# A change to a kernel

A Trainium2 kernel in raw Bass. Each change is traced through the code before it is run; then its result is given, and at the end why.

## The inputs

From the reference program:

~~~python
D_MODEL = 1024
BATCH = 1
SEQ = 512
DEPTH = 1
N_META = 16
CHUNK = 64
N_PAD = CHUNK - N_META
GLA_HEADS = 4
GLA_DK = 128
GLA_DV = 256
GLA_KEY = GLA_HEADS * GLA_DK
GLA_VAL = GLA_HEADS * GLA_DV
GATE_RANK = 16
GATE_TAU = 16.0
SSM_WIDTH = D_MODEL
SSM_GROUP = 16
SSM_GROUPS = SSM_WIDTH // SSM_GROUP
SSM_STATE = 64
D_FF = 4 * D_MODEL
EPS = 1e-6
Q_END = GLA_KEY
K_END = Q_END + GLA_KEY
V_END = K_END + GLA_VAL
R_END = V_END + GLA_VAL
A_END = R_END + GATE_RANK
U_END = A_END + SSM_WIDTH
G1_END = U_END + D_MODEL
IN_WIDTH = G1_END + D_MODEL
N_HEADS = 8
QK_NOPE_DIM = 64
QK_ROPE_DIM = 32
V_HEAD_DIM = 64
Q_LORA_RANK = 384
KV_LORA_RANK = 256
ROPE_BASE = 10000.0
Q_BLOCK = 128
QK_DIM = QK_NOPE_DIM + QK_ROPE_DIM
ATTN_WIDTH = N_HEADS * V_HEAD_DIM
CONV_CHANNELS = 512
CONV_KERNEL = 31
N_GROUPS = 4
EXPERTS_PER_GROUP = 8
TOP_K_IN_GROUP = 2
D_EXPERT = 128
IN_COLS = Q_LORA_RANK + KV_LORA_RANK + QK_ROPE_DIM + 2 * CONV_CHANNELS + 2 * D_MODEL
def setup_inputs(seed=0):
    out = dict(first_inputs(seed))
    for name, value in second_inputs(seed + 1).items():
        if name != "x":
            out[name + "_2"] = value
    return out
def setup_inputs(seed=0):
    import zlib
    import numpy as np
    out = dict(_drawn_inputs(seed))
    spreads = {}
    factors = {'a_re': 8.0,
     'b_re': 3.301,
     'b_im': 3.365,
     'c_re': 3.314,
     'c_im': 3.359,
     'b_glu': 4.515,
     'ada_b_2': 5.447,
     'norm1_g_2': 8.0,
     'norm2_g_2': 8.0,
     'q_norm_g_2': 8.0,
     'w_uq_2': 4.716,
     'kv_norm_g_2': 8.0,
     'conv_b_2': 8.0,
     'conv_ln_g_2': 8.0,
     'conv_ln_b_2': 8.0,
     'router_group_b_2': 8.0,
     'router_expert_b_2': 8.0,
     'final_norm_g_2': 2.754}
    for name, (base, spread) in spreads.items():
        noise = np.random.default_rng([zlib.crc32(name.encode()), seed]).standard_normal(out[name].shape)
        drawn = base * np.exp(spread * noise) if base else spread * noise
        out[name] = __import__('jax').numpy.asarray(drawn.astype(out[name].dtype))
    for name, factor in factors.items():
        out[name] = (out[name] * factor).astype(out[name].dtype)
    return out
~~~

## The kernel

This version passes the check below. Parts that the changes do not touch are left out, as marked.

~~~python
from contextlib import ExitStack
import math
import numpy as np
import concourse.bass as bass
from concourse import mybir
F32 = mybir.dt.float32
I32 = mybir.dt.int32
U32 = mybir.dt.uint32
F32R = mybir.dt.float32r
BF16 = mybir.dt.bfloat16
ALU = mybir.AluOpType
ACT = mybir.ActivationFunctionType
# ... lines 13 to 63 left out
ROW = 1024 + 8
# ... lines 65 to 79 left out
    def sig(self, *names):
        self.n += 1
        for name in names:
            self.table[name] = (self.sem, self.n)
        return self.sem, 1
    def own(self):
        return self.sem, self.n
    def end(self, *name):
        self.table[name] = (self.sem, self.n)
    def wait_ge(self, sem, value):
        if value > self.met.get(sem.name, 0):
            self.g.wait_ge(sem, value)
            self.met[sem.name] = value
class Banks:
    def __init__(self, banks):
        self.banks, self.place = banks, {}
# ... lines 96 to 100 left out
        before = self.tenant.get(i)
# ... lines 102 to 110 left out
    def at(self, *tile):
        return self.banks[self.place[tile]][:, :]
def program(nc, W, wmoe, mcst, vecs, cst, xT, wal, wgu, bc, rw, posr, posc, xslot, yslot, prep, bbar, ushuf, yshuf, out):
    ctx = ExitStack()
    with ctx:
        MUL, ADD, SUB, MAX = ALU.mult, ALU.add, ALU.subtract, ALU.max
        def semaphore(name):
            return ctx.enter_context(nc.semaphore(name))
        pe_done, act_done, dve_done, pool_done = [semaphore(n) for n in ("pe_done", "act_done", "dve_done", "pool_done")]
        ring_landed = [semaphore(f"ring_landed{i}") for i in range(RING)]
        slot_landed = [semaphore(f"slot_landed{i}") for i in range(RING + 3)]
        block_landed = [semaphore(f"block_landed{i}") for i in range(2)]
# ... lines 123 to 141 left out
        def at(*name):
            if not counted:
                return values.get(name, (pe_done, 0))
            return values[name]
# ... lines 146 to 149 left out
        banks = Banks([ctx.enter_context(nc.psum_tensor(f"bank{i}", [128, 512], F32)) for i in range(8)])
# ... lines 151 to 177 left out
        zt = tile("zeros", 36376, ROW)
# ... lines 179 to 184 left out
        dc, S, SC = tile("chunk_decay", 4288, 2, 9), tile("gla_state", 33808, 8, 256), tile("gla_scores", 35856, 2, 512)
# ... lines 186 to 191 left out
        own = tile("own_group", 4744, 8)
# ... lines 193 to 234 left out
        LT, L, HT = tile("logits_t", 10688, 512), tile("logits", 11200, 4, 36), tile("h_tokens", 11344, 4, ROW)
# ... lines 236 to 238 left out
        XS = tile("block", 0, 2, ROW)
# ... lines 240 to 242 left out
        YS, PD = tile("block_out", 6160, 2, 512), tile("hidden", 7184, 2, 512)
# ... lines 244 to 268 left out
        def b16(a):
            return a.unsqueeze(2).to_broadcast([128, 32, 16])
        def bc_(a, n):
            return a.unsqueeze(2).to_broadcast([128, 4, n])
# ... lines 273 to 289 left out
        def tensor(g):
# ... lines 291 to 536 left out
            def spread_scale(name):
                b = fresh(name, "scale")
                p.wait_ge(*at("inverse", name))
                for m in range(4):
                    t = mm(b[:, 128 * m:128 * m + 128], rt4[:, m:m + 1].to_broadcast([128, 128]), ident, True, True)
                t.then_inc(*p.sig((name, "scale")))
                banks.close(name, "scale")
# ... lines 544 to 732 left out
            def pick_block():
# ... lines 734 to 743 left out
                b = fresh("shares")
                p.wait_ge(*at("token_weights"))
                for m in range(4):
                    t = mm(b[:, 0:8], OH[:, m, :], HT[:, m, 1024:ROW], m == 0, m == 3)
                t.then_inc(*p.sig(("shares",)))
                banks.close("shares")
            def turn_block(n):
                for hf in range(2):
                    b = fresh("xt", n, hf)
                    p.wait_ge(block_landed[n % 2], 16 * ((n + 1) // 2))
                    for k in range(4):
                        t = g.transpose(b[:, 128 * k:128 * k + 128], XS[:, n % 2, 512 * hf + 128 * k:512 * hf + 128 * k + 128], ident)
                    t.then_inc(*p.sig(("xt", n, hf)))
                    banks.close("xt", n, hf)
            def gate_up(n, pr, kh):
# ... lines 759 to 762 left out
                b = fresh("gu", n, pr) if kh == 0 else banks.at("gu", n, pr)
# ... lines 764 to 766 left out
                t.then_inc(*p.sig(("gu", n, pr), ("part_used", c), ("xt_read", n)))
                if kh:
                    banks.close("gu", n, pr)
            def turn_hidden(n, pr):
                b = fresh("th", n, pr)
                p.wait_ge(*at("hidden", n, pr))
# ... lines 773 to 806 left out
        def scalar(g):
            a = Tally(g, act_done, values)
            def high(n):
# ... lines 810 to 812 left out
                g.activation(wst[:, side(n), 0, :], ringt[:, n % RING, :], ACT.Copy).then_inc(*a.sig(("high", n)))
# ... lines 814 to 817 left out
            def copies(name, i, per, cuts, out_of, scale=None):
                for j in range(per * i, per * i + per):
                    for c in range(cuts):
                        a.wait_ge(*at(name, j, c))
                        b, o = banks.at(name, j, c), out_of(j, c)
                        if scale is None:
                            g.activation(o, b[:, 0:o.shape[1]], ACT.Copy).then_inc(*a.sig(("free", name, j, c), (name + "_out", j, c)))
                        else:
                            g.activation(o, b[:, 0:o.shape[1]], ACT.Copy, scale=scale).then_inc(*a.sig(("free", name, j, c), (name + "_out", j, c)))
# ... lines 827 to 830 left out
            def root(name, o, dim, w):
                b = banks.at(*name)
                a.wait_ge(*at(*name))
                g.activation(o, b[:, 0:w], ACT.Sqrt, scale=1.0 / dim, bias=eps).then_inc(*a.sig(("free", *name), ("root", *name)))
# ... lines 835 to 843 left out
            for k in range(8):
                a.wait_ge(*at("xn_value", k))
                g.activation(xnh[:, k, :], HT0[:, k, :], ACT.Copy).then_inc(*a.sig(("xn_high", k)))
            a.wait_ge(wal_landed, 16)
            g.activation(walh, walt, ACT.Copy).then_inc(*a.sig(("wal_high",)))
# ... lines 849 to 854 left out
            g.activation(rho8, mag, ACT.Exp, scale=8.0).then_inc(*a.sig(("rho8",)))
# ... lines 856 to 865 left out
            def v_out(half):
                for m in range(5):
# ... lines 868 to 870 left out
                    g.activation(o, b if m < 4 else b[0:16, :], ACT.Copy).then_inc(*a.sig(("free", "v", half, m), ("v_out", half, m)))
# ... lines 872 to 877 left out
            for h in range(4):
                a.wait_ge(*at("gate_abs", h, 1))
                g.activation(e1[:, h, :], e1[:, h, :], ACT.Exp, scale=-1.0).then_inc(*a.sig(("gate_exp", h)))
# ... lines 881 to 885 left out
            def decays(h):
# ... lines 887 to 890 left out
                g.activation(QK[:, 2 * z, :], ex0, ACT.Exp, scale=sc).then_inc(*a.sig())
                g.activation(QK[:, 2 * z + 1, :], ex0, ACT.Exp, scale=-sc).then_inc(*a.sig())
                g.activation(ex2, cs[:, 16:NT], ACT.Exp, scale=sc).then_inc(*a.sig())
                a.wait_ge(*at("out_decay", h))
                g.activation(ex1, ex1, ACT.Exp, scale=sc).then_inc(*a.sig())
                g.activation(dc[:, z, 1:9], chunks(cs[:, 16:NT])[:, :, 63], ACT.Exp, scale=sc).then_inc(*a.sig(("decayed", h)))
            def u_out(i):
# ... lines 898 to 900 left out
                for j in (2 * i, 2 * i + 1):
                    for c in range(2):
                        a.wait_ge(*at("u", j, c))
                        o = U[:, j, :, 33 * c:33 * c + 33].rearrange("p s c -> p c s")
                        g.activation(o, in_chunks(banks.at("u", j, c)[:, 0:264]), ACT.Copy).then_inc(*a.sig(("free", "u", j, c), ("u_out", j, c)))
                    a.wait_ge(*a.own())
                    g.dma_start(ushuf[j].rearrange("s p c -> p s c"), U[:, j, :, :]).then_inc(u_stored, 16)
            def gate_r(i):
                for j in (2 * i, 2 * i + 1):
# ... lines 910 to 917 left out
                    g.activation(rt[2 * z + 1], b, ACT.Copy).then_inc(*a.sig(("free", "r", j, 0), ("r_out", j)))
# ... lines 919 to 931 left out
            for h in range(4):
# ... lines 933 to 936 left out
                g.activation(kst, banks.at("kst", h).rearrange("p (a m) -> p a m", a=4), ACT.Copy).then_inc(*a.sig(("free", "kst", h)))
                a.wait_ge(*at("ksm", h))
                g.activation(ksm[0:16, :], banks.at("ksm", h)[0:16, 0:128], ACT.Copy).then_inc(*a.sig(("free", "ksm", h), ("k_meta", h)))
# ... lines 940 to 954 left out
            def spread(cb):
# ... lines 956 to 960 left out
                for k in range(2):
                    for e in range(2):
                        r = slice(64 * e, 64 * e + 64)
                        x = BB[r, k, 64 * cb:64 * cb + 64].rearrange("p (q h) -> p q h", q=4)
                        g.activation(BZ2[r, :, 128 * k + e:128 * k + e + 121:8], x, ACT.Copy, scale=1.0 - 2 * k).then_inc(*a.sig(("b_spread", cb)))
            def moduli(cb):
                if cb > 1:
                    a.wait_ge(*at("scanned", cb - 2))
                g.activation(RHO[:, cb % 2, :, 1:65], rho8[:, 4 * cb:4 * cb + 4].unsqueeze(2).to_broadcast([128, 4, 64]), ACT.Copy).then_inc(
                    *a.sig(("moduli", cb)))
            def weights_turned(cb):
                for k in range(2):
                    a.wait_ge(*at("gt", cb, k))
                    g.activation(GT[:, cb % 2, k, :], banks.at("gt", cb, k), ACT.Copy).then_inc(*a.sig(("free", "gt", cb, k), ("g_turned", cb, k)))
            def toeplitz(cb):
# ... lines 976 to 979 left out
                for k in range(8):
                    g.activation(o[:, :, k], banks.at("kt", cb)[:, 0:128], ACT.Copy, scale=own[:, k:k + 1]).then_inc(
                        *a.sig(("free", "kt", cb), ("toeplitz", cb)))
            def across_out(cb):
# ... lines 984 to 986 left out
                for e in range(2):
                    a.wait_ge(*at("across", cb, e))
                    g.activation(YA[z][:, e::2, :], banks.at("across", cb, e)[:, 0:256].rearrange("p (q c) -> p q c", q=4), ACT.Copy).then_inc(
# ... lines 990 to 992 left out
            def gelu_square(cb):
                a.wait_ge(*at("y", cb))
                g.activation(YB[cb % 2], U[:, cb, :, 2:66], ACT.Square, scale=math.sqrt(0.044715)).then_inc(*a.sig(("gelu_square", cb)))
            def gelu_sigmoid(cb):
                a.wait_ge(*at("gelu_cube", cb))
                g.activation(YB[cb % 2], YB[cb % 2], ACT.Sigmoid, scale=2 * math.sqrt(2 / math.pi)).then_inc(*a.sig(("gelu_sig", cb)))
# ... lines 999 to 1025 left out
            def mixed_high(lo):
                for k in range(lo, lo + 4):
                    g.activation(in_chunks(gh[:, k, :]), by_token(k), ACT.Copy).then_inc(*a.sig(("g_high", k)))
# ... lines 1029 to 1032 left out
            for i in range(1, 4):
# ... lines 1034 to 1038 left out
                if i == 2:
                    a.wait_ge(*at("end", "ssm", "dve"))
                    a.wait_ge(*at("r_gated", 7))
                    for k in range(8):
                        g.activation(oh[:, k, :], O[:, k, :], ACT.Copy).then_inc(*a.sig(("o_high", k)))
# ... lines 1044 to 1054 left out
            for i in range(4):
                next_high("glua", i)
                next_high("glub", i)
                for j in (2 * i, 2 * i + 1):
# ... lines 1059 to 1066 left out
                    g.activation(mh[:, j, :], SZ[:, j, :], ACT.Copy).then_inc(*a.sig(("m_high", j)))
# ... lines 1068 to 1084 left out
            def root_by_token(name):
                a.wait_ge(*at(name))
                g.activation(rt4, banks.at(name)[:, 0:4], ACT.Sqrt, scale=1.0 / 1024, bias=eps).then_inc(*a.sig(("free", name), ("root", name)))
# ... lines 1088 to 1090 left out
            for i in range(4):
# ... lines 1092 to 1094 left out
                for j in (2 * i, 2 * i + 1):
# ... lines 1096 to 1098 left out
                    g.activation(Z[:, j, :], b, ACT.Copy).then_inc(*a.sig(("free", "wo", j, 0), ("wo_out", j)))
            root_by_token("mix_post")
            a.wait_ge(*at("end", "wo", "pe"))
            for k in range(8):
                a.wait_ge(*at("ffn_pre", "x", k))
                g.activation(hh[:, k, :], X[:, k, :], ACT.Identity, scale=vec("g_ffn_pre")[:, k:k + 1]).then_inc(*a.sig(("h_high", k)))
# ... lines 1105 to 1107 left out
            for hf in range(2):
# ... lines 1109 to 1117 left out
                for i in range(8):
# ... lines 1119 to 1121 left out
                    for j in (i - 1, i):
                        if hf == 0:
                            a.wait_ge(*at("f2", 0, j))
                            g.activation(Z[:, j, :], banks.at("f2", 0, j), ACT.Copy).then_inc(*a.sig(("free", "f2", 0, j), ("f2_half", j)))
# ... lines 1126 to 1141 left out
            def conv_gate(i):
                next_high("cin", i)
                for j in (2 * i, 2 * i + 1):
                    a.wait_ge(*at("cin", j, 0))
                    b = banks.at("cin", j, 0)
                    if j < 4:
                        g.activation(CA[:, j, :], b, ACT.Copy).then_inc(*a.sig(("free", "cin", j, 0), ("cin_out", j)))
# ... lines 1149 to 1162 left out
            for i in range(3):
                next_high("lat", i)
                for j in (2 * i, 2 * i + 1):
                    if j < 5:
                        a.wait_ge(*at("lat", j, 0))
                        g.activation(LAT[:, j, :], banks.at("lat", j, 0), ACT.Copy).then_inc(*a.sig(("free", "lat", j, 0), ("lat_out", j)))
# ... lines 1169 to 1178 left out
            for name, lo, n, h in (("q_ms", 0, 3, qlh), ("kv_ms", 3, 2, kvh)):
# ... lines 1180 to 1184 left out
                for k in range(n):
                    a.wait_ge(*at("lat_value", lo + k))
                    g.activation(h[:, k, :], LAT[:, lo + k, :], ACT.Copy).then_inc(*a.sig(("lat_high", lo + k)))
# ... lines 1188 to 1194 left out
            for i in range(2):
                next_high("uq", i)
                for h in range(4 * i, 4 * i + 4):
                    a.wait_ge(*at("uq", h, 0))
                    g.activation(QH[0:64, h, :], banks.at("uq", h, 0)[0:64, :], ACT.Copy).then_inc(*a.sig(("uq_out", h)))
            next_high("kv", 0)
            for h in range(8):
                a.wait_ge(*at("kh", h))
                g.activation(KH[0:64, h, :], banks.at("kh", h)[0:64, :], ACT.Copy).then_inc(*a.sig(("free", "kh", h), ("kh_ready",)))
# ... lines 1204 to 1209 left out
            for m in range(4):
                a.wait_ge(*at("v2", m))
                g.activation(V2[:, m, :], banks.at("v2", m), ACT.Copy).then_inc(*a.sig(("free", "v2", m), ("v2_ready",)))
            a.wait_ge(*at("end", "heads", "pe"))
            for h in range(8):
                for kb in range(4):
# ... lines 1216 to 1218 left out
                    g.activation(PT[kb], banks.at("pt", h, kb), ACT.Copy).then_inc(*a.sig(("free", "pt", h, kb), ("probs_t", h)))
                if h < 7:
                    soften(h + 1)
                if h % 2:
                    a.wait_ge(*at("attended", h))
                    g.activation(ath[:, h // 2, :], banks.at("pv", h // 2), ACT.Copy).then_inc(*a.sig(("at_high", h // 2)))
# ... lines 1225 to 1236 left out
            a.wait_ge(*at("end", "attention", "pe"))
            for c in range(4):
                a.wait_ge(*at("conv_silu", c))
                g.activation(cvh[:, c, :], CO[:, c, :], ACT.Copy).then_inc(*a.sig(("cv_high", c)))
            for i in range(2):
                next_high("oa", i)
            for i in range(2):
                next_high("oc", i)
                for j in range(4 * i, 4 * i + 4):
                    a.wait_ge(*at("mixed2", j))
                    g.activation(m2h[:, j, :], GA[:, j, :], ACT.Copy).then_inc(*a.sig(("m2_high", j)))
            for i in range(4):
                if i < 3:
                    next_high("wo2", i)
                if i == 3:
                    root_table()
                for j in (2 * i, 2 * i + 1):
                    a.wait_ge(*at("x2", j))
                    square_to_add("moe_pre", j, X[:, j, :])
            a.wait_ge(*at("end", "mix2", "pe"))
            def rows_out(r, hf):
                a.wait_ge(*at("rows", r, hf))
                g.activation(ROWS[:, r, 512 * hf:512 * hf + 512], banks.at("rows", r, hf), ACT.Copy).then_inc(
                    *a.sig(("free", "rows", r, hf), ("rows_out", r)))
            rows_out(0, 0)
            rows_out(0, 1)
            root_by_token("moe_pre")
            rows_out(1, 0)
            for k in range(8):
                a.wait_ge(*at("hb_value", k))
                g.activation(HB[:, k, :], HB[:, k, :], ACT.Identity, bias=ada[3][:, k:k + 1]).then_inc(*a.sig(("hb", k)))
                if k == 1:
                    rows_out(1, 1)
            def tokens(name, o, m):
                for hf in range(2):
                    a.wait_ge(*at(name, m, hf))
                    g.activation(o[:, m, 512 * hf:512 * hf + 512], banks.at(name, m, hf), ACT.Copy).then_inc(
                        *a.sig(("free", name, m, hf), (name + "_out", m)))
            a.wait_ge(*at("end", "mix2", "dve"))
            tokens("xtk", XTK, 0)
            a.wait_ge(*a.own())
            g.activation(small[:, 40:41], eps, ACT.Exp).then_inc(*a.sig())
            for m in range(4):
                tokens("ht", HT, m)
            tokens("xtk", XTK, 1)
            a.wait_ge(*at("exp_in"))
            g.activation(RO["eg"], RO["eg"], ACT.Exp).then_inc(*a.sig())
            g.activation(RO["exx"], RO["exx"], ACT.Exp).then_inc(*a.sig(("exps",)))
            tokens("xtk", XTK, 2)
            tokens("xtk", XTK, 3)
            a.end("end", "routing", "act")
            def part(c):
                y = c % NP
                a.wait_ge(slot_landed[c % NS], 16 * (c // NS + 1))
                if c >= NP:
                    a.wait_ge(*at("part_used", c - NP))
                elif c < 2:
                    a.wait_ge(*at("used", SPL[-2 + c] if len(SPL) % 2 == 0 else SPL[-1 - c]))
                    a.wait_ge(*at("used", SPL[-1]))
                else:
                    a.wait_ge(*at("end", "routing", "pe"))
                    a.wait_ge(*at("end", "routing", "dve"))
                g.activation(parts[y][:, 0, :], slots[c % NS], ACT.Copy).then_inc(*a.sig(("part_high", c)))
            def turn_block(n):
                z = n % 2
                for hf in range(2):
                    a.wait_ge(*at("xt", n, hf))
                    if n > 1:
                        a.wait_ge(*at("xt_read", n - 2))
                    g.activation(XH[z][:, 4 * hf:4 * hf + 4, :], banks.at("xt", n, hf).rearrange("p (k m) -> p k m", k=4), ACT.Copy).then_inc(
                        *a.sig(("xt_high", n, hf)))
            def turn_hidden(n, pr):
                a.wait_ge(*at("th", n, pr))
                if n or pr > 1:
                    a.wait_ge(*at("th_read", *((n, pr - 2) if pr > 1 else (n - 1, pr + 2))))
                g.activation(TH[:, pr % 2, :], banks.at("th", n, pr)[:, 0:256], ACT.Copy).then_inc(*a.sig(("th_high", n, pr)))
            def gate(n, pr):
                d = PD[:, pr % 2, :].rearrange("p (x e m) -> p x e m", x=2, e=2)
                gu = banks.at("gu", n, pr).rearrange("p (e x m) -> p e x m", e=2, x=2)
                a.wait_ge(*at("gu", n, pr))
# ... lines 1317 to 1322 stand in the diff
                    part(upto[0])
                    upto[0] += 1
            part(0)
            part(1)
            upto[0] = 2
            turn_block(0)
            for n in range(NB):
                for pr in range(4):
                    parts_for(PLACE[n, "ex", 2 * pr])
                    before = (n, pr - 1) if pr else (n - 1, 3)
                    if pr or n:
                        turn_hidden(*before)
                    parts_for(PLACE[n, "ex", 2 * pr + 1])
                    gate(n, pr)
                    if pr or n:
                        parts_for(PLACE[before[0], "dn", before[1]])
                    if pr == 2 and n < NB - 1:
                        turn_block(n + 1)
            turn_hidden(NB - 1, 3)
            for m in range(4):
                c = ss[:, m:m + 1]
                a.wait_ge(*at("y_added", m))
                g.activation(XTK[:, m, :], HT[:, m, 0:1024], ACT.Square, accum_out=c).then_inc(*a.sig())
                a.wait_ge(*a.own())
                g.activation(c, c, ACT.Sqrt, scale=1.0 / 1024, bias=eps).then_inc(*a.sig(("y_root", m)))
        def low(t, g, n):
            t.wait_ge(*at("high", n))
            hi = wst[:, side(n), 0, :].bitcast(F32)
            g.tensor_tensor(wst[:, side(n), 1, :], ringt[:, n % RING, :], hi, SUB).then_inc(*t.sig(("low", n), ("released", n)))
        def vector(g):
            v = Tally(g, dve_done, values)
            def next_low(name, i):
                k = ORDER[UNIT[name, i]] + 1
                if k < len(SPL) and SPL[k] not in POOL_LOW:
                    low(v, g, SPL[k])
            def inverse(o, *need):
                v.wait_ge(*at(*need))
                g.reciprocal(o, o).then_inc(*v.sig(("inverse", *need)))
            def scaled(k, o, x, gain, inv, name):
                v.wait_ge(*inv)
                g.scalar_tensor_tensor(out=o, in0=x, scalar=gain, in1=rs, op0=MUL, op1=MUL).then_inc(*v.sig((name, k)))
            low(v, g, 0)
            inverse(rst[:, 512:NT], "root", "ms", 1)
            inverse(rst[:, 0:512], "root", "ms", 0)
            v.wait_ge(vecs_landed, 16)
            v.wait_ge(*v.own())
            for k in range(9):
                if k < 8:
                    v.wait_ge(x_landed[k // 2], 16)
                    g.scalar_tensor_tensor(out=HT0[:, k, :], in0=HT0[:, k, :], scalar=vec("g_mix_pre")[:, k:k + 1], in1=rst,
                                           op0=MUL, op1=MUL).then_inc(*v.sig(("xn_value", k)))
                if k % 2:
                    v.wait_ge(*at("xn_high", k - 1))
                    g.tensor_tensor(xnl[:, k - 1, :], HT0[:, k - 1, :], xnh[:, k - 1, :].bitcast(F32), SUB).then_inc(*v.sig(("xn", k - 1)))
            v.wait_ge(*at("wal_high"))
            g.tensor_tensor(wall, walt, walh.bitcast(F32), SUB).then_inc(*v.sig(("wal",)))
            def alow_out():
                for h, (lo, hi) in enumerate(HALVES):
                    v.wait_ge(*at("alow", h))
                    g.tensor_copy(alow[0:16, lo:hi], banks.at("alow", h)[0:16, 0:hi - lo]).then_inc(*v.sig(("free", "alow", h), ("a_low",)))
            def reduce_angle(r, theta, n):
                g.tensor_scalar(n, theta, 1.0 / (2 * math.pi), MAGIC, MUL, ADD).then_inc(*v.sig())
                v.wait_ge(*v.own())
                g.tensor_scalar(n, n, -MAGIC, None, ADD).then_inc(*v.sig())
                v.wait_ge(*v.own())
                g.scalar_tensor_tensor(out=r, in0=n, scalar=-C1, in1=theta, op0=MUL, op1=ADD).then_inc(*v.sig())
                v.wait_ge(*v.own())
                g.scalar_tensor_tensor(out=r, in0=n, scalar=-C2, in1=r, op0=MUL, op1=ADD).then_inc(*v.sig())
                v.wait_ge(*v.own())
                g.scalar_tensor_tensor(out=r, in0=n, scalar=-C3, in1=r, op0=MUL, op1=ADD).then_inc(*v.sig())
                v.wait_ge(*v.own())
            def product(o, x, y):
                n = o.shape[1]
                t = [tE[:, k, 0:32 * n].rearrange("p (n g) -> p n g", g=32) for k in range(4)]
                v.wait_ge(*v.own())
                g.tensor_tensor(t[0], x[:, :, 0, :], y[:, :, 0, :], MUL).then_inc(*v.sig())
                g.tensor_tensor(t[1], x[:, :, 1, :], y[:, :, 1, :], MUL).then_inc(*v.sig())
                g.tensor_tensor(t[2], x[:, :, 0, :], y[:, :, 1, :], MUL).then_inc(*v.sig())
                g.tensor_tensor(t[3], x[:, :, 1, :], y[:, :, 0, :], MUL).then_inc(*v.sig())
                v.wait_ge(*v.own())
# ... lines 1403 to 1415 left out
            def phasors(x):
                product(x[:, 2:3], x[:, 1:2], x[:, 1:2])
                product(x[:, 3:5], x[:, 1:3], x[:, 2:3].to_broadcast([128, 2, 2, 32]))
                product(x[:, 5:9], x[:, 1:5], x[:, 4:5].to_broadcast([128, 4, 2, 32]))
            def turns(cb):
# ... lines 1421 to 1424 left out
                xa = [EA[:, :, k, gs].rearrange("p a q -> p q a").unsqueeze(3).to_broadcast([128, 4, 9, 8]) for k in range(2)]
                xb = [EB[:, 0:8, k, gs].rearrange("p b q -> p q b").unsqueeze(2).to_broadcast([128, 4, 9, 8]) for k in range(2)]
# ... lines 1427 to 1434 left out
            def weights_out(cb):
                z = cb % 2
                gs = slice(4 * cb, 4 * cb + 4)
                pw = [PW[:, :, k, gs].rearrange("p j g -> p g j").unsqueeze(3).to_broadcast([128, 4, 9, 16]) for k in range(2)]
                c_r, c_i = [x[:, gs, :].unsqueeze(2).to_broadcast([128, 4, 9, 16]) for x in (cr, ci)]
# ... lines 1440 to 1503 left out
            def decays(h):
# ... lines 1505 to 1516 left out
                g.tensor_tensor(chunks(ex0), cx, cx[:, :, 32:33].to_broadcast([128, 8, 64]), SUB).then_inc(*v.sig(("in_decay", h)))
                g.tensor_tensor(chunks(ex1[:, 16:NT]), cx[:, :, 63:64].to_broadcast([128, 8, 64]), cx, SUB).then_inc(*v.sig())
                g.tensor_tensor(ex1[:, 0:16], cs[:, 15:16].to_broadcast([128, 16]), cs[:, 0:16], SUB).then_inc(*v.sig(("out_decay", h)))
            def scale(h):
# ... lines 1521 to 1579 left out
            scale(0)
            next_low("u", 0)
            weights_out(5)
            for h in range(4):
# ... lines 1584 to 1616 left out
                if h < 3:
# ... lines 1618 to 1620 left out
                    scale(h + 1)
# ... lines 1622 to 1631 left out
            def weights_in(cb):
                if cb:
                    v.wait_ge(*at("gt", cb - 1, 1))
                pw = [PW[:, 7::-1, k, 4 * cb:4 * cb + 4].rearrange("p j g -> p g j").unsqueeze(3).to_broadcast([128, 4, 8, 16])
                      for k in range(2)]
                bb = [BB[:, k, 64 * cb:64 * cb + 64].rearrange("p (g h) -> p g h", h=16).unsqueeze(2).to_broadcast([128, 4, 8, 16])
# ... lines 1638 to 1645 left out
            def scan(cb):
# ... lines 1647 to 1654 left out
                g.tensor_tensor(t[2], s[0], e[:, 1], MUL).then_inc(*v.sig(("free", "sx", cb, 0)))
                v.wait_ge(*at("sx", cb, 1))
                g.tensor_tensor(t[1], s[1], e[:, 1], MUL).then_inc(*v.sig())
                g.tensor_tensor(t[3], s[1], e[:, 0], MUL).then_inc(*v.sig(("free", "sx", cb, 1)))
# ... lines 1659 to 1671 left out
                turn = [e[:, k:k + 1, :, 1:65].to_broadcast([128, 2, 4, 64]) for k in range(2)]
# ... lines 1673 to 1767 left out
            def residual(name, after, gain, then=None):
                inverse_by_token(after)
                scale = banks.at(after, "scale")
                v.wait_ge(*at(after, "scale"))
                for k in range(10):
# ... lines 1773 to 1777 left out
                    if k < 8:
                        if name == "ffn_pre":
                            v.wait_ge(*at("wo_out", k))
                        g.scalar_tensor_tensor(out=Z[:, k, :], in0=Z[:, k, :], scalar=gain[:, k:k + 1], in1=scale, op0=MUL, op1=MUL).then_inc(
                            *v.sig((name, "z", k), ("free", after, "scale")))
# ... lines 1783 to 1859 left out
            v.wait_ge(*at("attn_pre", "scale"))
            for k in range(9):
                if k < 8:
                    v.wait_ge(*at("attn_pre", "x", k))
                    g.scalar_tensor_tensor(out=mt[:, k, :], in0=X[:, k, :], scalar=g1[:, k:k + 1], in1=banks.at("attn_pre", "scale"),
                                           op0=MUL, op1=MUL).then_inc(*v.sig(("h2_value", k), ("free", "attn_pre", "scale")))
# ... lines 1866 to 2023 left out
            v.wait_ge(*at("moe_pre", "scale"))
            for k in range(8):
                g.scalar_tensor_tensor(out=HB[:, k, :], in0=X[:, k, :], scalar=g2[:, k:k + 1], in1=banks.at("moe_pre", "scale"), op0=MUL, op1=MUL).then_inc(
                    *v.sig(("hb_value", k), ("free", "moe_pre", "scale")))
            v.wait_ge(*at("logits"))
            g.tensor_copy(LT[0:36, :], banks.at("logits")[0:36, :]).then_inc(*v.sig(("free", "logits"), ("lt",)))
            rbv = vec("rb").unsqueeze(1).to_broadcast([128, 4, 36])
            v.wait_ge(*at("logits_t"))
            g.tensor_tensor(L, banks.at("logits_t")[:, 0:144].rearrange("p (m c) -> p m c", m=4), rbv, ADD).then_inc(*v.sig(("free", "logits_t")))
            def first_max(oh_, x, m, n, rev, *name):
# ... lines 2034 to 2036 left out
                g.tensor_tensor(oh_, oh_, rev.unsqueeze(1).to_broadcast([128, 4, n]), MUL).then_inc(*v.sig())
# ... lines 2038 to 2054 left out
            ng = rk[:, 7, :]
            v.wait_ge(*v.own())
            g.tensor_scalar(nb, ng, 0.0, None, ALU.is_gt).then_inc(*v.sig())
            for lim in (128.0, 256.0, 384.0):
                v.wait_ge(*v.own())
                g.scalar_tensor_tensor(out=nb, in0=ng, scalar=lim, in1=nb, op0=ALU.is_gt, op1=ADD).then_inc(*v.sig())
            g.memset(s4[:, 0:1], 0.0).then_inc(*v.sig())
            for q in range(3):
                v.wait_ge(*v.own())
                g.tensor_tensor(s4[:, q + 1:q + 2], s4[:, q:q + 1], nb[:, q:q + 1], ADD).then_inc(*v.sig())
            blk, off, mult = MCT[:, 152:152 + NB], MCT[:, 128:140], MCT[:, 140:152]
            v.wait_ge(route_landed, 32)
            v.wait_ge(*v.own())
            g.tensor_scalar(bgr, blk, s4[:, 1:2], None, ALU.is_ge).then_inc(*v.sig())
            for q in (2, 3):
                v.wait_ge(*v.own())
                g.scalar_tensor_tensor(out=bgr, in0=blk, scalar=s4[:, q:q + 1], in1=bgr, op0=ALU.is_ge, op1=ADD).then_inc(*v.sig())
            v.wait_ge(*v.own())
            g.tensor_tensor(ixf, bgr.unsqueeze(2).to_broadcast([128, NB, 12]), mult.unsqueeze(1).to_broadcast([128, NB, 12]), MUL).then_inc(*v.sig())
            v.wait_ge(*v.own())
            g.tensor_tensor(ixf, ixf, off.unsqueeze(1).to_broadcast([128, NB, 12]), ADD).then_inc(*v.sig())
            v.wait_ge(*v.own())
            g.tensor_copy(IX[:, 4:4 + NB * 12], ixf.rearrange("p b u -> p (b u)")).then_inc(*v.sig(("weight_rows",)))
            g.tensor_scalar(RO["s128"], s4, 128.0, None, MUL).then_inc(*v.sig())
            v.wait_ge(*v.own())
            g.tensor_tensor(rk[:, 0:4, :], rk[:, 0:4, :], RO["s128"].unsqueeze(1).to_broadcast([128, 4, 4]), ADD).then_inc(*v.sig())
            v.wait_ge(*v.own())
            g.tensor_tensor(rk[:, 0:4, :], rk[:, 0:4, :], og_, MUL).then_inc(*v.sig())
            v.wait_ge(*v.own())
            g.tensor_reduce(RO["sl"], rk[:, 0:4, :], AX, ADD).then_inc(*v.sig())
            v.wait_ge(*v.own())
            g.tensor_copy(IX[:, 0:4], RO["sl"]).then_inc(*v.sig(("token_rows",)))
            v.wait_ge(iota_landed, 16)
            for m in range(4):
                g.tensor_scalar(OH[:, m, :], iota, RO["sl"][:, m:m + 1], None, ALU.is_equal).then_inc(*v.sig(("slot_hot",)))
            g.tensor_tensor(RO["tmp4"], LE, og_.unsqueeze(2).to_broadcast([128, 4, 8, 4]), MUL).then_inc(*v.sig())
            v.wait_ge(*v.own())
            g.tensor_reduce(es, RO["tmp4"], AX, ADD).then_inc(*v.sig())
            v.wait_ge(*v.own())
            g.tensor_reduce(RO["m1"], es, AX, MAX).then_inc(*v.sig())
            v.wait_ge(*v.own())
            g.tensor_tensor(exx, es, bc_(RO["m1"], 8), SUB).then_inc(*v.sig(("exp_in",)))
            first_max(o1, es, RO["m1"], 8, con("rev8"))
            v.wait_ge(*v.own())
            g.scalar_tensor_tensor(out=es2, in0=o1, scalar=BIG, in1=es, op0=MUL, op1=ADD).then_inc(*v.sig())
            v.wait_ge(*v.own())
            g.tensor_reduce(RO["m2"], es2, AX, MAX).then_inc(*v.sig())
            first_max(o2, es2, RO["m2"], 8, con("rev8"))
            v.wait_ge(*v.own())
            g.tensor_tensor(o1, o1, o2, ADD).then_inc(*v.sig())
            v.wait_ge(*v.own())
            v.wait_ge(*at("exps"))
            g.tensor_tensor(wn, exx, o1, MUL).then_inc(*v.sig())
            g.tensor_reduce(RO["sg"], eg, AX, ADD).then_inc(*v.sig())
            v.wait_ge(*v.own())
            g.reciprocal(RO["gv"], RO["sg"]).then_inc(*v.sig())
            g.tensor_reduce(RO["sw"], wn, AX, ADD).then_inc(*v.sig())
            v.wait_ge(*v.own())
            g.reciprocal(RO["sw"], RO["sw"]).then_inc(*v.sig())
            v.wait_ge(*v.own())
            g.tensor_tensor(RO["sw"], RO["sw"], RO["gv"], MUL).then_inc(*v.sig())
            v.wait_ge(*v.own())
            g.tensor_tensor(wn, wn, bc_(RO["sw"], 8), MUL).then_inc(*v.sig())
            v.wait_ge(*v.own())
            g.tensor_copy(HT[:, :, 1024:ROW], wn).then_inc(*v.sig(("token_weights",)))
            v.end("end", "routing", "dve")
            def part(c):
                y = c % NP
                v.wait_ge(*at("part_high", c))
                g.tensor_tensor(parts[y][:, 1, :], slots[c % NS], parts[y][:, 0, :].bitcast(F32), SUB).then_inc(*v.sig(("part", c)))
            def turn_block(n):
                z = n % 2
                for hf in range(2):
                    v.wait_ge(*at("xt_high", n, hf))
                    k = slice(4 * hf, 4 * hf + 4)
                    b = banks.at("xt", n, hf).rearrange("p (k m) -> p k m", k=4)
                    g.tensor_tensor(XL[z][:, k, :], b, XH[z][:, k, :].bitcast(F32), SUB).then_inc(*v.sig(("free", "xt", n, hf), ("xt_split", n, hf)))
            def turn_hidden(n, pr):
                z = pr % 2
                v.wait_ge(*at("th_high", n, pr))
# ... lines 2135 to 2150 stand in the diff
                    v.wait_ge(*at("rows_out", 0))
                    if n:
                        v.wait_ge(y_stored, 16 * n)
                    g.tensor_tensor(YS[:, hf, :], banks.at("y", n, hf), ROWS[:, 0, 512 * hf:512 * hf + 512], MUL).then_inc(
                        *v.sig(("free", "y", n, hf), ("y_out", n)))
            upto = [0]
            def parts_for(c):
                while upto[0] < min(c + NP, NG):
                    part(upto[0])
                    upto[0] += 1
            part(0)
            turn_block(0)
# ... lines 2163 to 2169 stand in the diff
                    parts_for(PLACE[n, "ex", 2 * pr])
                    before = (n, pr - 1) if pr else (n - 1, 3)
                    if pr or n:
                        turn_hidden(*before)
                    parts_for(PLACE[n, "ex", 2 * pr + 1])
                    hidden(n, pr)
                    if pr or n:
                        parts_for(PLACE[before[0], "dn", before[1]])
                        if before[1] == 3:
                            block_out(before[0])
                    if pr == 2 and n < NB - 1:
                        turn_block(n + 1)
            turn_hidden(NB - 1, 3)
            block_out(NB - 1)
            v.wait_ge(*at("rows_out", 1))
            def finish(m):
                y = HT[:, m, 0:1024]
                v.wait_ge(*at("y_root", m))
                g.reciprocal(ss[:, 4 + m:5 + m], ss[:, m:m + 1]).then_inc(*v.sig())
                v.wait_ge(*v.own())
                g.scalar_tensor_tensor(out=y, in0=y, scalar=ss[:, 4 + m:5 + m], in1=ROWS[:, 1, :], op0=MUL, op1=MUL).then_inc(*v.sig(("out", "rows", m)))
            for m in range(4):
                v.wait_ge(back_landed[m], 16)
                v.wait_ge(*at("xtk_out", 3))
                g.tensor_tensor(HT[:, m, 0:1024], HT[:, m, 0:1024], XTK[:, m, :], ADD).then_inc(*v.sig(("y_added", m)))
                if m:
                    finish(m - 1)
            finish(3)
        def gpsimd(g):
            q = Tally(g, pool_done, values)
            def next_low(name, i):
                k = ORDER[UNIT[name, i]] + 1
                if k < len(SPL) and SPL[k] in POOL_LOW:
                    q.wait_ge(*q.own())
                    low(q, g, SPL[k])
            def gate_r(i):
                for j in (2 * i, 2 * i + 1):
                    z = j % 2
                    q.wait_ge(*at("r_out", j))
                    q.wait_ge(*at("head", j // 2, j % 2))
                    q.wait_ge(*q.own())
                    g.tensor_tensor(rt[2 * z], rt[2 * z], rt[2 * z + 1], MUL).then_inc(*q.sig())
                    q.wait_ge(*q.own())
                    g.tensor_tensor(O[:, j, :], O[:, j, :], rt[2 * z], MUL).then_inc(*q.sig(("r_gated", j)))
            for k in (1, 3, 5, 7):
                q.wait_ge(*at("xn_high", k))
                q.wait_ge(*q.own())
                g.tensor_tensor(xnl[:, k, :], HT0[:, k, :], xnh[:, k, :].bitcast(F32), SUB).then_inc(*q.sig(("xn", k)))
            q.wait_ge(*q.own())
            g.memset(zt, 0.0).then_inc(*q.sig(("zeros",)))
            q.wait_ge(slots_cleared, 16 * NB)
            def store_turns(cb):
                q.wait_ge(*at("turns", cb))
                g.dma_start(prep[cb][:, 1152:PREP], TU[cb % 2].rearrange("p k x -> p (k x)")).then_inc(turn_stored[cb % 2], 16)
            def store_weights(cb):
                q.wait_ge(*at("weights_out", cb))
                g.dma_start(prep[cb][:, 0:1152], WO[cb % 2].rearrange("p k x -> p (k x)")).then_inc(weights_stored[cb % 2], 16)
            for cb in range(4):
                store_turns(cb)
            for cb in range(3):
                store_weights(cb)
            for cb in range(4, 8):
                store_turns(cb)
            for z in range(2):
                q.wait_ge(turn_stored[z], 64)
            g.memset(SC, 0.0).then_inc(*q.sig(("scores_zero",)))
            store_weights(3)
            store_weights(4)
            q.wait_ge(*at("parameters"))
            g.dma_start(bbar, BC[:, 0:2, :].rearrange("p k x -> p (k x)")).then_inc(bbar_stored, 16)
            for cb in range(5, 8):
                store_weights(cb)
            gate_r(0)
            q.wait_ge(*at("end", "gla", "pe"))
            q.wait_ge(*at("end", "gla", "act"))
            q.wait_ge(*at("end", "gla", "dve"))
            q.wait_ge(*q.own())
            g.memset(RHO[:, :, :, 0:1], 0.0).then_inc(*q.sig())
            g.memset(BZ2, 0.0).then_inc(*q.sig(("spread_zero",)))
            gate_r(1)
# ... lines 2250 to 2276 left out
            g.tensor_copy(KH[64:96, :, :], kpe[64:96, :].unsqueeze(1).to_broadcast([32, 8, 512])).then_inc(*q.sig(("kpe_ready",)))
# ... lines 2278 to 2310 left out
        def sync(g):
# ... lines 2312 to 2383 left out
            def load_block(n):
                if n > 1:
                    s.wait_ge(*at("hidden", n - 2, 3))
                g.dma_start(XS[:, n % 2, :], xslot[128 * n:128 * n + 128, :]).then_inc(block_landed[n % 2], 16)
# ... lines 2388 to 2401 left out
        for engine in (tensor, scalar, vector, gpsimd, sync):
# ... lines 2403 to 2435 left out
    own = p[:, None] % 8 == np.arange(8)[None, :]
# ... lines 2437 to 2492 left out
def kernel(**inputs):
# ... lines 2494 to 2499 left out
    args["xslot"] = nc.dram_tensor("xslot", (128 * NB, ROW), F32, kind="Internal").ap()
# ... lines 2501 to 2509 left out
~~~

## The check

Each version is built for the chip and then run in the instruction-level simulator with its race detector on. The run must end, and the outputs must be finite and agree with the reference within bounds. A version can fail by a data race, a semaphore race, a deadlock, NaN or inf, wrong values, a read of memory that it has not written, or a refusal by the build. The simulator fills memory that was never written with NaN and refuses most reads of bytes that still belong to an earlier tile.

## Change 1, to the kernel above

~~~diff
--- before.py
+++ after.py
@@ -1317,6 +1317,13 @@
                 if n or pr > 1:
                     a.wait_ge(*at("th", *((n, pr - 2) if pr > 1 else (n - 1, pr + 2))))
                 g.activation(d[:, 0], gu[:, :, 0, :], ACT.Sigmoid).then_inc(*a.sig(("gate_sig", n, pr)))
+                if n:
+                    a.wait_ge(block_landed[n % 2], 16 * ((n + 1) // 2))
+                else:
+                    a.wait_ge(*at("shares_in"))
+                for e in range(2):
+                    c = XS[:, n % 2, 1024 + 2 * pr + e:1025 + 2 * pr + e]
+                    g.activation(d[:, 1, e, :], gu[:, e, 1, :], ACT.Copy, scale=c).then_inc(*a.sig(("share_up", n, pr)))
             upto = [0]
             def parts_for(c):
                 while upto[0] < min(c + NP, NG):
@@ -2135,16 +2142,13 @@
                 g.tensor_tensor(TL[:, z, :], banks.at("th", n, pr)[:, 0:256], TH[:, z, :].bitcast(F32), SUB).then_inc(
                     *v.sig(("free", "th", n, pr), ("th_split", n, pr)))
             def hidden(n, pr):
-                z = n % 2
                 d = PD[:, pr % 2, :].rearrange("p (x e m) -> p x e m", x=2, e=2)
                 gu = banks.at("gu", n, pr).rearrange("p (e x m) -> p e x m", e=2, x=2)
-                c = XS[:, z, 1024 + 2 * pr:1026 + 2 * pr].unsqueeze(2).to_broadcast([128, 2, 128])
                 v.wait_ge(*at("gate_sig", n, pr))
                 g.tensor_tensor(d[:, 0], d[:, 0], gu[:, :, 0, :], MUL).then_inc(*v.sig())
                 v.wait_ge(*v.own())
-                g.tensor_tensor(d[:, 0], d[:, 0], gu[:, :, 1, :], MUL).then_inc(*v.sig(("free", "gu", n, pr)))
-                v.wait_ge(*v.own())
-                g.tensor_tensor(d[:, 0], d[:, 0], c, MUL).then_inc(*v.sig(("hidden", n, pr)))
+                v.wait_ge(*at("share_up", n, pr))
+                g.tensor_tensor(d[:, 0], d[:, 0], d[:, 1], MUL).then_inc(*v.sig(("free", "gu", n, pr), ("hidden", n, pr)))
             def block_out(n):
                 for hf in range(2):
                     v.wait_ge(*at("y", n, hf))
@@ -2163,7 +2167,7 @@
             part(1)
             upto[0] = 2
             v.wait_ge(*at("shares"))
-            g.tensor_copy(XS[:, 0, 1024:ROW], banks.at("shares")[:, 0:8]).then_inc(*v.sig(("free", "shares")))
+            g.tensor_copy(XS[:, 0, 1024:ROW], banks.at("shares")[:, 0:8]).then_inc(*v.sig(("free", "shares"), ("shares_in",)))
             v.wait_ge(*v.own())
             for n in range(NB):
                 for pr in range(4):
~~~

### Trace

1. The diff, hunk by hunk.
- Hunk 1, scalar `gate(n, pr)`: after the Sigmoid, a wait on `block_landed[n % 2]` (n > 0) or on `shares_in` (n = 0), then two Copy activations. They read columns of PSUM bank `("gu", n, pr)` and one column of `XS` as scale, write `d[:, 1, e, :]` in `PD`, and signal `share_up` on `act_done`.
- Hunk 2, vector `hidden(n, pr)`: drops the read of `XS` and one multiply, waits on `share_up`, multiplies `d[:, 0]` by `d[:, 1]`; `("free", "gu")` moves to the last multiply.
- Hunk 3, vector: the copy of `shares` into `XS[:, 0, 1024:ROW]` also records `shares_in`.

2. Layout and legality. `gu` is `"p (e x m)"` with e=2, x=2, so m=128: columns 0:128 are gate of expert 0, 128:256 up of expert 0, 256:384 gate of expert 1, 384:512 up of expert 1. `d` is `"p (x e m)"`: `d[:, 0]` is columns 0:256 of `PD[:, pr % 2, :]`, `d[:, 1]` is 256:512. The new activation reads [128,128] fp32 from PSUM and writes [128,128] to SBUF, with a [128,1] SBUF scale. For pr=3, e=1 the scale column is 1024+6+1 = 1031, inside ROW = 1032. The Trainium skill, ScalarE: Activation LUTs, allows a per-partition pointer as scale. The last multiply has two SBUF inputs, both from partition 0. Nothing here is illegal, and no tile is added.

3. Values. Before: sigmoid(g)·g·up·share. After: (sigmoid(g)·g)·(up·share), with share column 1024+2pr+e for expert e, the same column the broadcast gave. Only the rounding order differs.

4. Is the `XS` share column landed when ScalarE reads it? For n=0, `shares_in` is the DVE copy's own increment. For n>0 the wait is 16·((n+1)//2): n=1 gives 16 on `block_landed[1]`, n=2 gives 16 on `block_landed[0]`, n=3 gives 32 on [1], n=4 gives 32 on [0]. Block 0 comes through `pick_block` and the `shares` copy, so block 2 is the first load on semaphore 0, which fits these counts. The tensor engine's `turn_block` uses the identical expression. The next increment on that semaphore is load n+2, issued after `s.wait_ge(*at("hidden", n, 3))`, which follows `share_up(n, 3)`, so the wait cannot be met by a later load.

5. Overwrite of `XS[:, n % 2]` by load n+2: `hidden(n, 3)` is signalled by the multiply that waits on `share_up(n, 3)`. That value counts every earlier ScalarE increment on `act_done`, so all eight share reads of block n are behind it. Closed.

6. Reuse of `d[:, 1]`. Reader: the last multiply of `hidden(n, pr-2)`. Writer: the Copy in `gate(n, pr)`, behind `a.wait_ge(*at("th", n, pr-2))`. The tensor `turn_hidden` signals `th` after `p.wait_ge(*at("hidden", n, pr))`, so the old read is finished. For (0,0) and (0,1) no wait is needed from an earlier trip. Whether columns 256:512 of `PD` held another use lies in omitted lines; no printed line uses them.

7. The name table. `a.sig(("share_up", n, pr))` runs twice and the second call overwrites `table[name]`, so `v.wait_ge(*at("share_up"))` waits for the e=1 Copy, two increments after `gate_sig`. The read of `d[:, 1]` is therefore ordered after both writes. The bank is freed by the multiply that follows this wait, so the next matmul into it is behind all ScalarE reads.

8. Deadlock? For n=0 ScalarE waits on `shares_in`. The vector queue before it holds `part(0)`, `turn_block(0)`, `part(1)`, which need `part_high` 0, 1 and `xt_high(0, hf)`, all issued on ScalarE before the loop. `shares` needs `token_weights`, earlier still. For n>0, load n needs `hidden(n-2, 3)`, which precedes `gate(n, ·)`. No cycle.

9. The bank `("gu", n, pr)` between ScalarE and VectorE. In the passing code the accesses form a chain: ScalarE's Sigmoid reads the bank and signals `gate_sig`; VectorE waits on `gate_sig`, then reads the bank twice. ScalarE never touched the bank after `gate_sig`. The same discipline shows in `turn_block` and `turn_hidden`, where VectorE waits on `xt_high` and `th_high`.

10. After the change, trip (0,0): let the Sigmoid raise `act_done` to k. VectorE passes `v.wait_ge(*at("gate_sig", 0, 0))` at k and runs `g.tensor_tensor(d[:, 0], d[:, 0], gu[:, :, 0, :], MUL)`, reading columns 0:128 and 256:384 of the bank on partitions 0 to 127. ScalarE, after the Sigmoid, waits only on `shares_in`, a DVE value set before the loop, and runs the Copies k+1 and k+2, reading columns 128:256 and 384:512 of the same bank on partitions 0 to 127.

11. Does any line order these? VectorE's wait on `share_up` stands after the first multiply, not before it. ScalarE has no wait on the first multiply, whose `v.sig()` carries no name at all. Earlier waits do not help: VectorE's `parts_for` and `turn_hidden` waits come before `gate_sig` in ScalarE's count, and ScalarE's waits precede the Sigmoid or concern `XS`. For a middle trip, (2,1), the wait `block_landed[0] >= 16` is long met; for the last trip, (NB-1,3), likewise. On every trip VectorE's first multiply waits for the Sigmoid and not for the Copies, and the Copies follow the Sigmoid in ScalarE's queue with no wait for that multiply.

12. Is read against read at disjoint columns harmless? The Trainium skill, PSUM — Partial Sum Buffer, states that two different engines on one bank and quadrant at once collide, a ScalarE read with a VectorE read included, whether they touch the same bytes or disjoint columns, and that colliding reads return wrong data. The bank is one 2 KiB `[128, 512]` fp32 tensor and both accesses span all four quadrants. This is a PSUM bank conflict with nothing ordering the pair.

13. Weighing. Operands, indices, values, `XS` landing and reuse, `PD` reuse and the wait graph all close. The one open item is the unordered pair on bank `("gu", n, pr)`: the first multiply of `hidden` against the two new Copies of `gate`. It exists on every trip, first at (0,0), and does not depend on data. The forecast is a failure as a data race by PSUM bank conflict; the remaining doubt is whether the detector counts two reads.

Verdict before the run: it fails with a data race (chance of passing: 10 in 100).

### Result

The version failed with a data race.

~~~text
PsumBankConflict: PSUM bank conflict (core 0): DVE READ(bank0) and the earlier Activation READ(bank0) both use PSUM bank 0, partitions 0-31, and nothing orders them: the earlier instruction is Activation instruction #760 and engine DVE is only synchronized with Activation instructions through #758.
Prior Instruction I-9523 : ACT Activation out=[dt.float32@hidden_186_set+384:[[1024, 128], [1, 128]]] in=[dt.float32@bank0_set+384:[[512, 128], [1, 128]], 0, dt.float32@block_178_set+1025:[[2064, 128], [1, 1]], 0] func=ActivationFunctionType.Copy  update:S[act_done]++1
Current Instruction I-12455 : DVE TensorTensor wait:S[act_done]>=742 out=[dt.float32@hidden_186_set:[[1024, 128], [1, 256]]] in=[dt.float32@hidden_186_set:[[1024, 128], [1, 256]], dt.float32@bank0_set:[[512, 128], [256, 2], [1, 128]]] op=AluOpType.mult  update:S[dve_done]++1
~~~

## Trying a fix

Steps 10 to 12 found this. Activation #760 is the e=1 Copy of (0,0), by scale column 1025 and output offset 384; the DVE multiply's `act_done` wait of 742 reaches only the Sigmoid, #758. Waiting for `share_up` before that multiply supplies the missing order without a return signal.

~~~diff
--- before.py
+++ after.py
@@ -2145,8 +2145,7 @@
                 d = PD[:, pr % 2, :].rearrange("p (x e m) -> p x e m", x=2, e=2)
                 gu = banks.at("gu", n, pr).rearrange("p (e x m) -> p e x m", e=2, x=2)
-                v.wait_ge(*at("gate_sig", n, pr))
+                v.wait_ge(*at("share_up", n, pr))
                 g.tensor_tensor(d[:, 0], d[:, 0], gu[:, :, 0, :], MUL).then_inc(*v.sig())
                 v.wait_ge(*v.own())
-                v.wait_ge(*at("share_up", n, pr))
                 g.tensor_tensor(d[:, 0], d[:, 0], d[:, 1], MUL).then_inc(*v.sig(("free", "gu", n, pr), ("hidden", n, pr)))
             def block_out(n):
~~~

The name `share_up` holds the second Copy's count, so both Copies and the Sigmoid finish before VectorE touches the bank, on every trip. The Copies need only `shares_in` or a landed block, never this `hidden`, so no cycle appears. The later multiply still precedes the bank's release. What remains is a left-out reader of `PD` columns 256:512 or a fault beyond the first trip, both unlikely. Chance of passing: 91 in 100.

The patched version passed the check.

The run confirms that waiting for `share_up` before the first multiply cures the fault in the simulator; the patched version was not run on a chip. The forecast's "need only" is too narrow: the Copies also queue behind the Sigmoid's `a.wait_ge(*at("gu", n, pr))`. Naming the first multiply's signal and holding the Copies for it would order the same pair the other way; that version was not run.

## Why change 1 failed

Two engines on one PSUM bank and quadrant must be ordered, reads and disjoint columns included, by the Trainium skill, PSUM — Partial Sum Buffer. Before the change the Sigmoid was the only read of the bank in `gate`, so `gate_sig` protected the multiply. A chip would be harmed when the reads overlap: that page reports a collision error and wrong data for colliding readers (this kernel not run on a chip).

The trace in hindsight. Steps 10 to 12 decided it and hold. One clause of step 8 is false for n = 1: `load_block` waits on `hidden` only under `if n > 1`, so load 1 needs no `hidden` there, and the finding of no cycle stands. Step 6 names the reader and the wait only for `pr > 1`: for n > 0 with pr 0 or 1 they are `hidden(n - 1, pr + 2)` and the wait on `th` of (n - 1, pr + 2), and its finding stands. Step 13's doubt is settled: the detector counts two reads. Steps 4 and 8 rested partly on left-out lines (the body of `pick_block`, which blocks `load_block` is called for), step 6 on no omitted use of `PD` columns 256:512, and step 7's freeing on the unprinted `fresh`; the patched version keeps all those accesses and passed, so they hold in the simulator. The patched run showed no other fault.

To carry over. When part of a PSUM bank's readout moves to a second engine, check that each new read is ordered against every access of that bank by the other engine, in either direction; a wait on a signal given before the new read does not order that read. Two reads by two engines at disjoint columns of one bank and quadrant still need ordering.
